# A change to a kernel

A Trainium2 kernel in raw Bass. Each change is traced through the code before it is run; then its result is given, and at the end why.

## The inputs

From the reference program:

~~~python
D_MODEL = 1024
BATCH = 1
SEQ = 512
DEPTH = 1
HEAD_DIM = 64
SB_HEADS = 8
SB_WIDTH = SB_HEADS * HEAD_DIM
RW_HEADS = 8
RW_WIDTH = RW_HEADS * HEAD_DIM
DECAY_LORA = 64
ICLR_LORA = 64
GATE_LORA = 160
N_BRANCHES = 2
SHIFT_WIDTH = 3 * RW_WIDTH + DECAY_LORA + ICLR_LORA + GATE_LORA
IN_COLS = 3 * SB_WIDTH + SHIFT_WIDTH + N_BRANCHES * D_MODEL
N_GROUPS = 4
EXPERTS_PER_GROUP = 8
N_EXPERTS = N_GROUPS * EXPERTS_PER_GROUP
TOP_K_IN_GROUP = 2
D_EXPERT = 512
Q_BLOCK = 128
NORM_EPS = 1e-6
GN_EPS = 64e-5
L2_EPS = 1e-12
kernel_name = 'hybrid_stickbreak_rwkv7_hmoe_block'
_drawn_inputs = setup_inputs
def setup_inputs(seed: int = 0) -> dict:
    key = jax.random.key(seed)
    ks = jax.random.split(key, 32)
    f32 = jnp.float32
    L = DEPTH
    def nrm(k, shape, scale):
        return jax.random.normal(k, shape, f32) * scale
    return {
        'x': nrm(ks[0], (BATCH, SEQ, D_MODEL), 1.0),
        'c': nrm(ks[1], (BATCH, D_MODEL), 1.0),
        'w_mod': nrm(ks[2], (L, D_MODEL, 6 * D_MODEL), 0.5 * D_MODEL ** -0.5),
        'b_mod': nrm(ks[3], (L, 6 * D_MODEL), 0.01),
        'norm_gains': 1.0 + nrm(ks[4], (L, 4, D_MODEL), 0.02),
        'w_in': nrm(ks[5], (L, D_MODEL, IN_COLS), D_MODEL ** -0.5),
        'gate_bias': nrm(ks[6], (L, N_BRANCHES * D_MODEL), 0.01),
        'shift_mu': jax.random.uniform(ks[7], (L, SHIFT_WIDTH), f32),
        'w0': nrm(ks[8], (L, RW_WIDTH), 0.5),
        'w_decay_up': nrm(ks[9], (L, DECAY_LORA, RW_WIDTH), 0.5 * DECAY_LORA ** -0.5),
        'a0': nrm(ks[10], (L, RW_WIDTH), 0.1),
        'w_iclr_up': nrm(ks[11], (L, ICLR_LORA, RW_WIDTH), ICLR_LORA ** -0.5),
        'w_gate_up': nrm(ks[12], (L, GATE_LORA, RW_WIDTH), GATE_LORA ** -0.5),
        'k_k': 0.85 + nrm(ks[13], (L, RW_WIDTH), 0.05),
        'k_a': 1.0 + nrm(ks[14], (L, RW_WIDTH), 0.05),
        'r_k': nrm(ks[15], (L, RW_HEADS, HEAD_DIM), 0.1),
        'lnx_w': 1.0 + nrm(ks[16], (L, RW_WIDTH), 0.02),
        'lnx_b': nrm(ks[17], (L, RW_WIDTH), 0.01),
        'w_o_sb': nrm(ks[18], (L, SB_WIDTH, D_MODEL), SB_WIDTH ** -0.5),
        'w_o_rw': nrm(ks[19], (L, RW_WIDTH, D_MODEL), RW_WIDTH ** -0.5),
        'w_out': nrm(ks[20], (L, D_MODEL, D_MODEL), D_MODEL ** -0.5),
        'w_group': nrm(ks[21], (L, D_MODEL, N_GROUPS), D_MODEL ** -0.5),
        'w_router': nrm(ks[22], (L, D_MODEL, N_EXPERTS), D_MODEL ** -0.5),
        'w_up1': nrm(ks[23], (L, N_EXPERTS, D_MODEL, D_EXPERT), D_MODEL ** -0.5),
        'w_up3': nrm(ks[24], (L, N_EXPERTS, D_MODEL, D_EXPERT), D_MODEL ** -0.5),
        'w_down': nrm(ks[25], (L, N_EXPERTS, D_EXPERT, D_MODEL), D_EXPERT ** -0.5),
    }
def setup_inputs(seed=0):
    import zlib
    import numpy as np
    out = dict(_drawn_inputs(seed))
    spreads = {}
    factors = {'gate_bias': 7.372, 'k_k': 4.407, 'lnx_w': 3.122, 'lnx_b': 8.0}
    for name, (base, spread) in spreads.items():
        noise = np.random.default_rng([zlib.crc32(name.encode()), seed]).standard_normal(out[name].shape)
        drawn = base * np.exp(spread * noise) if base else spread * noise
        out[name] = __import__('jax').numpy.asarray(drawn.astype(out[name].dtype))
    for name, factor in factors.items():
        out[name] = (out[name] * factor).astype(out[name].dtype)
    return out
~~~

## The kernel

This version passes the check below. Parts that the changes do not touch are left out, as marked.

~~~python
from contextlib import ExitStack
import numpy as np
import concourse.bass as bass
from concourse import mybir
F32 = mybir.dt.float32
F32R = mybir.dt.float32r
I32 = mybir.dt.int32
ALU = mybir.AluOpType
ACT = mybir.ActivationFunctionType
AX = mybir.AxisListType.X
P = 128
T = 512
D = 1024
KD = D // P
NT = T // P
# ... lines 16 to 20 left out
NCH = T // C
# ... lines 22 to 25 left out
NSET = 3
LOOPED = 30
MAXO = 18
LAST = LOOPED + MAXO
MAXB = LAST + E - LOOPED
# ... lines 31 to 39 left out
WID = [T - P * j for j in range(NT)]
ZW = 1280
_widths = [("ident", 128), ("ones", 128), ("eps", 4), ("ntri", 128), ("nones", 128), ("blk", 128), ("before", 128),
# ... lines 43 to 54 left out
_pw = _rows + [("c", 8), ("bmod", 16), ("g0", 8), ("silc", 8), ("omka", 4), ("A1", 8), ("SH1", 8), ("ss", 16), ("rs", 16),
# ... lines 56 to 62 left out
def constants():
# ... lines 64 to 69 left out
    put("ident", p == q)
# ... lines 71 to 74 left out
    put("before", p < q)
# ... lines 76 to 87 left out
    put("dest", np.concatenate([p + P * np.arange(4)[None, :] + T * ch - NOWHERE for ch in range(2)], 1))
    put("slot", p % CAP + CAP * np.array([[0, 1, 2, LAST, LAST + 1]]))
    put("eps", np.broadcast_to(np.array([[1e-6, 64e-5, 1.0, 0.0]]), (P, 4)))
    return m
def build(nc, x, c, w_mod, b_mod, gains, w_in, gate_bias, shift_mu, w0, w_decay_up, a0, w_iclr_up, w_gate_up,
# ... lines 93 to 95 left out
    with ctx:
# ... lines 97 to 100 left out
        h2_dram = nc.dram_tensor("h2_rows", [T, D], F32, kind="Internal").ap()
# ... lines 102 to 105 left out
        with (nc.sbuf_tensor("results", [P, D], F32R) as yo, nc.sbuf_tensor("key_rows", [P, 2, T], F32) as key_rows,
              nc.sbuf_tensor("key_diagonals", [P, 2, NT, P], F32) as key_diag):
            pass
        h_lo_first = sb("h_lower_first", [P, 6, T], F32R)
        with (nc.sbuf_tensor("w_upper", [P, 3, KD, P], F32R) as w_hi, nc.sbuf_tensor("h_lower_last", [P, 2, T], F32R) as h_lo_last,
              nc.sbuf_tensor("w_lower1", [P, 4096], F32R) as w_lo1, nc.sbuf_tensor("w_lower2", [P, 4096], F32R) as w_lo2,
              nc.sbuf_tensor("between0", [P, 6 * 2048], F32), nc.sbuf_tensor("wo1_lower", [P, KD, T], F32R) as wo1_lower,
              nc.sbuf_tensor("between1", [P, 7 * 2048], F32), nc.sbuf_tensor("h_upper", [P, KD, T], F32R) as h_hi):
            pass
        with nc.sbuf_tensor("m_lower", [P, KD, T], F32R) as m_lower:
            pass
        with (nc.sbuf_tensor("over0", [P, 4096], F32), nc.sbuf_tensor("wo0_lower", [P, KD, 512], F32R) as wo0_lower,
              nc.sbuf_tensor("over1", [P, 4096 + 1024], F32), nc.sbuf_tensor("m_upper0", [P, 6, 512], F32R) as m_upper0,
              nc.sbuf_tensor("over2", [P, 7 * 2048], F32), nc.sbuf_tensor("wo0_upper0", [P, 4, 512], F32R) as wo0_upper0,
              nc.sbuf_tensor("over3", [P, 2048], F32), nc.sbuf_tensor("wo0_upper1", [P, 4, 512], F32R) as wo0_upper1,
              nc.sbuf_tensor("over4", [P, 2048], F32), nc.sbuf_tensor("m_upper1", [P, 2, 512], F32R) as m_upper1,
              nc.sbuf_tensor("over5", [P, 3072], F32), nc.sbuf_tensor("wo1_upper", [P, KD, 512], F32R) as wo1_upper):
            pass
        with (nc.sbuf_tensor("on0", [P, 3 * 4096 + 2 * 2048], F32), nc.sbuf_tensor("orw_upper0", [P, 2, D], F32R) as orw_upper0,
              nc.sbuf_tensor("on1", [P, 5 * 2048], F32), nc.sbuf_tensor("orw_upper1", [P, 2, D], F32R) as orw_upper1,
              nc.sbuf_tensor("on2", [P, 2048], F32), nc.sbuf_tensor("y_lower", [P, FT, T], F32R) as y_lo,
              nc.sbuf_tensor("on3", [P, 3 * 2048], F32), nc.sbuf_tensor("orw_lower1", [P, 2, D], F32R) as orw_lower1):
            pass
        ring = sb("ring", [P, 3, 4096])
        with nc.sbuf_tensor("below", [P, 10 * 2048], F32), nc.sbuf_tensor("sp_parts", [P, 4, ZW], F32R) as sp_parts:
            pass
        with nc.sbuf_tensor("under_back", [P, 12 * 2048 + 512], F32), nc.sbuf_tensor("back", [P, NSET, T], F32R) as back:
            pass
        arena = sb("arena", [P, 17, 2048])
        hT = arena[:, 15:17, :].rearrange("p a (k t) -> p (a k) t", t=T)
        tri_r = sb("tri_r", [P, 2, P], F32R)
        prow = sb("prow", [NROW, P])
        raw = sb("raw", [P, 2, T + 1])
# ... lines 139 to 148 left out
        ps = ctx.enter_context(nc.psum_tensor("ps", [P, 8, 512], F32))
# ... lines 150 to 153 left out
        def V(name, i=None, n=1):
            a, w = PAR[name]
            return par[:, a:a + w] if i is None else par[:, a + i:a + i + n]
        def S(i, n=1):
# ... lines 158 to 196 left out
        h_first = S(3, 2).rearrange("p (k t) -> p k t", t=T)
# ... lines 198 to 203 left out
        osb = raw[:, :, 1:T + 1]
# ... lines 205 to 212 left out
        acc = x1
        x1_rows = [S(i)[:, 0:D] for i in (0, 1, 15, 16)]
        route2 = ST[:, :, :].rearrange("p b n -> p (b n)")
        key, w_slot, w_now, std2 = route2[:, 0:2 * NT], route2[:, 8:8 + MAXB], route2[:, 64:64 + NSET], route2[:, 72:72 + NT]
        slot_key = route2[:, 80:80 + NSET]
        selw = SAs[:, :, :].rearrange("p b n -> p (b n)")[:, 0:2 * NT * MAXB].rearrange("p (c t b) -> p c t b", c=2, t=NT)
        def two_banks(a):
            return a.rearrange("p (h n) -> p h n", h=2)
        def whole(t):
            return ps[:, FIN_BANK[t]:FIN_BANK[t] + 2, :]
# ... lines 223 to 240 left out
        act_link, dve_link = sem("act_link"), sem("dve_link")
# ... lines 242 to 274 left out
        register_pass = sem("register_pass")
        y_done, rstd1, x1_ready, rstd2, x1T_done, x1T_evac = (sem(n) for n in (
            "y_done", "rstd1", "x1_ready", "rstd2", "x1T_done", "x1T_evac"))
        half_squared = sem("half_squared")
        h2_moved, table_ready = sem("h2_moved"), sem("table_ready")
        logit_done, gsum_ready, oh_ready, rank_done, factor_ready, table_done, route_ready = (sem(n) for n in (
            "logit_done", "gsum_ready", "oh_ready", "rank_done", "factor_ready", "table_done", "route_ready"))
        w_in_sem = [[sem(f"expert_w{m}_in{u}") for m in range(3)] for u in range(NSET)]
        up_half = sem("up_half")
        zeroed, idx_link = sem("zeroed"), sem("idx_link")
        w_now_ready, back_step = sem("w_now_ready"), sem("back_step")
        back_done, back_added, yo_upper, x1_back = (sem(n) for n in (
            "back_done", "back_added", "yo_upper", "x1_back"))
        hg_done, hg_ready, up_done, sil_ready, hid_ready, ht_done, ht_ready, down_done, yo_ready = (sem(n) for n in (
            "hg_done", "hg_ready", "up_done", "sil_ready", "hid_ready", "ht_done", "ht_ready", "down_done", "yo_ready"))
# ... lines 290 to 295 stand in the diff
        N_SMALL = 1
        FILL_ATT = 2
        X_BANK = (0, 1, 2, 3, 4, 3, 5, 6)
        LATE_BANK = (2, 3, 4, 5, 2, 3, 2, 3)
        GRAM_FILL = (1, 2)
        GR_PART = 6
        GN_BANK = (0, 1, 6, 7, 4, 5, 0, 1)
        HP_BANK = (0, 1, 6, 7)
        wv = w_in.rearrange("o (k p) n -> p (o k) n", k=KD)
        mv = w_mod.rearrange("o (p k) n -> p (o k) n", k=KD)
        def win(a, n):
            return wv[:, :, a:a + n], KD * n
        mod = [(mv[:, :, 512 * j:512 * j + 512], 4096) for j in range(12)]
        wo = w_out.rearrange("o (k p) n -> p (o k) n", p=P)
        gate_q = [win(COL_GATE + 256 * j, 256) for j in range(8)]
# ... lines 311 to 323 left out
        before = {}
        for n, sl in enumerate(slot_of):
            shared = {1: (1, 3, 4), 3: (1, 3), 4: (1, 4)}.get(sl, (sl,))
            before[n] = max([i for i in range(n) if slot_of[i] in shared], default=None)
# ... lines 328 to 393 left out
        def _(sp):
            sp.wait_ge(params_in, 16 * N_SMALL)
            for n, (name, src, width, sl) in enumerate(chunk_table):
                if before[n] is not None:
                    s, v = used_by(before[n])
# ... lines 399 to 439 left out
            sp.wait_ge(h2_moved, 16 * NT)
# ... lines 441 to 464 left out
            with sp.Else():
                sp.nop()
            sp.nop()
            again = sp.value_load(nblk_i[0:1, 20:21], min_val=LOOPED // NSET - 1, max_val=(LOOPED + MAXO) // NSET - 1)
            for u in range(E - LOOPED):
                sp.wait_ge(up_half, NSET * again + (u + 1))
                sp.sem_inc(register_pass, 1)
                load_expert(sp, u, 0, LOOPED + u)
                sp.wait_ge(up_done, NSET * again + (u + 1))
                sp.sem_inc(register_pass, 1)
                load_expert(sp, u, 1, LOOPED + u)
                sp.wait_ge(down_done, NSET * again + (u + 1))
                sp.sem_inc(register_pass, 1)
                load_expert(sp, u, 2, LOOPED + u)
            sp.wait_ge(up_done, NSET * again + NSET)
# ... lines 480 to 489 stand in the diff
                pool.wait_ge(h_rounded, k + 1)
                nc.gpsimd.tensor_tensor(h_lo[k], h_first[:, k, :], h_hi[:, k, :].bitcast(F32), ALU.subtract).then_inc(h_split[0], 1)
            pool.wait_ge(pa_done, N_RW + 6 * FT)
            for k in range(KD):
                nc.gpsimd.tensor_tensor(hT[:, k, :], h_hi[:, k, :].bitcast(F32), h_lo[k].bitcast(F32), ALU.add).then_inc(h_split[0], 1)
            def diag(buf, ready):
                for j in range(NT):
                    v = buf[:, OFF[j]:OFF[j] + P]
                    last = nc.gpsimd.affine_select(out=v, in_=v, compare_op=ALU.is_gt, fill=0.0, base=0,
                                                   pattern=[[1, P]], channel_multiplier=-1)
                last.then_inc(ready, 1)
            for p in range(NH // 2):
                for i in range(2):
                    pool.wait_ge(sp_ready, 2 * p + i + 1)
                    diag(e_buf[i], sp_masked)
# ... lines 505 to 530 left out
            pool.wait_ge(h2_moved, 16 * NT)
            pool.wait_ge(table_ready, 1)
            def gather_rows(u, index):
                nc.gpsimd.indirect_dma_start(
                    out=hrow[u], out_offset=None, in_=h2_dram, in_offset=bass.IndirectOffsetOnAxis(ap=index, axis=0),
                    bounds_check=T - 1, oob_is_err=False).then_inc(hrow_in[u], 16)
# ... lines 537 to 539 left out
            again = pool.value_load(nblk_i[0:1, 20:21], min_val=LOOPED // NSET - 1, max_val=(LOOPED + MAXO) // NSET - 1)
            pool.wait_ge(x1T_done, NT + 1)
            nc.gpsimd.memset(S(3), 0.0)
            nc.gpsimd.memset(S(4), 0.0).then_inc(zeroed, 1)
            pool.wait_ge(table_ready, 2)
            nc.gpsimd.tensor_copy(w_now, w_slot[:, 0:NSET]).then_inc(w_now_ready, NSET)
            with pool.Fori(0, again) as it:
                for u in range(NSET):
                    pool.wait_ge(hg_done, NSET * it + (u + 1))
                    nc.gpsimd.tensor_copy(idx_now[:, u:u + 1], idx_i[:, bass.ds(NSET * it + (NSET + u), 1)]).then_inc(idx_link, 1)
                    pool.wait_ge(idx_link, NSET * it + (u + 1))
                    pool.sem_inc(register_pass, 1)
                    gather_rows(u, idx_now[:, u:u + 1])
                    pool.wait_ge(yo_ready, NSET * it + (u + 1))
                    nc.gpsimd.tensor_copy(w_now[:, u:u + 1], w_slot[:, bass.ds(NSET * it + (NSET + u), 1)]).then_inc(w_now_ready, 1)
            for u in range(E - LOOPED):
# ... lines 556 to 562 stand in the diff
        @block.scalar
        def _(act):
            links = [0]
            def link(ins):
                links[0] += 1
                ins.then_inc(act_link, 1)
                act.wait_ge(act_link, links[0])
            A = nc.scalar.activation
            act.dma_start(V("c"), c.rearrange("o (p k) -> p (o k)", k=KD)).then_inc(params_in, 16)
            act.dma_start(cst[:, 0:NEARLY], consts[:, 0:NEARLY]).then_inc(consts_in, 16)
            act.dma_start(xin[:, :, :], x.rearrange("o (t p) n -> p (o t) n", p=P)).then_inc(x_in, 16)
            act.wait_ge(params_in, 16 * N_SMALL)
            link(A(V("silc"), V("c"), ACT.Sigmoid))
            act.dma_start(erow[0:2 * KD, :], b_mod[0:1, 0:2 * D].rearrange("o (f p) -> (o f) p", p=P)).then_inc(rows_in, 16)
            act.dma_start(erow[2 * KD:3 * KD, :], gains[0, 0:1, :].rearrange("g (f p) -> (g f) p", p=P)).then_inc(rows_in, 16)
            act.wait_ge(prow_zero, 1)
# ... lines 579 to 591 left out
            nc.scalar.preload_act_table_set("natural_log_exp_and_others")
# ... lines 593 to 595 left out
            link(A(V("ss", 0, 4), V("ss", 0, 4), ACT.Ln, scale=1.0 / D, bias=eps_rms))
            A(V("rs", 8, 4), V("ss", 0, 4), ACT.Exp, scale=-0.5).then_inc(rstd0, 1)
            act.wait_ge(mod_done, 1)
            def weight_upper(n):
# ... lines 600 to 603 left out
                A(upper(n), chunk(name, KD)[:, ks, cols], ACT.Copy).then_inc(w_rounded, 1)
            weight_upper(0)
            weight_upper(1)
            for k in range(KD):
# ... lines 608 to 610 left out
                if k % 2 == 0:
                    act.wait_ge(xT_done, k + 1)
                    A(h_first[:, k, :], ps[:, X_BANK[k], :], ACT.Identity, scale=V("A1", k), bias=V("SH1", k)).then_inc(xT_even, 1)
# ... lines 614 to 616 left out
                A(h_hi[:, k, :], h_first[:, k, :], ACT.Copy).then_inc(h_rounded, 1)
            g = 0
            def evac(dst, func, **kw):
                nonlocal g
                act.wait_ge(pa_done, g + 1)
                bank = ps[:, g % 6, 0:T]
# ... lines 623 to 626 left out
            for n in range(N_RW):
                if n >= 2:
                    act.wait_ge(shifted, n - 1)
                evac(raw[0:32 if n == 2 else P, n % 2, 1:T + 1], ACT.Copy)
# ... lines 631 to 640 left out
            for f in range(FT):
                evac(S4(s_g)[:, f, :], ACT.Copy)
            act.wait_ge(cum_ready, 1)
            A(S(s_P), S(s_cum), ACT.Exp, scale=-DECAY)
            A(S(s_Pi), S(s_cum), ACT.Exp, scale=DECAY)
            A(S(s_sig), S(s_sig), ACT.Exp, scale=-DECAY).then_inc(exps_ready, 1)
# ... lines 647 to 649 left out
            A(S(s_kk2), S(s_kk2), ACT.Exp, scale=-0.5).then_inc(rn_ready, 1)
            for f in range(FT):
                weight_upper(N_RW + 4 + f)
                evac(S4(s_q)[:, f, :], ACT.Copy, scale=HD ** -0.5)
            for f in range(FT):
                weight_upper(N_RW + 8 + f)
                evac(S4(s_ka)[:, f, :], ACT.Copy)
            act.wait_ge(tok_src, 1)
            for t in range(NT):
                evac(S4(s_va)[:, t, :], ACT.Copy)
            for n in range(0, 3 * NCH, 2):
# ... lines 661 to 663 left out
                A(dst[0:64, cc, :, :], src[:, :, 0:64], ACT.Copy)
                A(dst[64:128, cc, :, :], src[:, :, 64:128], ACT.Copy).then_inc(tr_act, 1)
            act.wait_ge(lora_in, 16 * 5)
            A(tri_r[:, 0, :], K("ntri"), ACT.Copy)
            A(tri_r[:, 1, :], K("nones"), ACT.Copy).then_inc(lora_tri, 1)
            nc.scalar.preload_act_table_set("natural_log_exp_and_others")
            def log_term(h):
# ... lines 671 to 675 left out
                link(A(l_buf[i], l_buf[i], ACT.Exp, scale=-1.0))
                A(l_buf[i], l_buf[i], ACT.Ln, bias=one).then_inc(log_ready, 1)
            def round_term(h):
                act.wait_ge(sp_masked, h + 1)
                A(sp_hi[h % 2], e_buf[h % 2], ACT.Copy).then_inc(sp_rounded, 1)
# ... lines 681 to 686 left out
            def values_out(p):
                act.wait_ge(av_all, 2 * p + 2)
                A(S4(s_q)[:, p, :], ps[:, 6, :], ACT.Copy).then_inc(ysb_ready, 1)
# ... lines 690 to 702 left out
            for place in (s_X, s_W):
                A(S(place).rearrange("p (g t) -> p g t", t=C), eyeb, ACT.Copy).then_inc(eye_copied, 1)
# ... lines 705 to 708 left out
            def w_out_of_psum(n):
# ... lines 710 to 714 left out
                A(by_parity(chk[s_W][:, n % FT]), ps[:, 0:2, 0:256].rearrange("p h (c t) -> p h c t", t=C),
                  ACT.Copy).then_inc(invw_evac, 1)
            def swap_halves(f):
                act.wait_ge(gram_evac, 3 * f + 1)
                turned = lambda i, a: by_parity(chk[i][a:a + HD, f])[:, 1 - f % 2]
                A(turned(s_XT, HD), turned(s_W, 0), ACT.Copy)
                A(turned(s_XT, 0), turned(s_W, HD), ACT.Copy).then_inc(invt_swap, 1)
            def output_evac(n):
# ... lines 723 to 725 left out
                A(osb[:, n % 2, :], ps[:, 2 + n % 2, :], ACT.Copy).then_inc(osb_evac, 1)
# ... lines 727 to 738 left out
            for b in range(4):
                act.wait_ge(hp_done, 2 * (b // 2) + 2)
                for f0 in range(2):
                    first = 4 * (b // 2) + (b + f0) % 2
                    A(tok[s_H][:, first:first + 3:2, f0::2, :],
                      ps[:, HP_BANK[b], :].rearrange("p (c f d) -> p c f d", c=2, f=FT)[:, :, f0::2, :],
                      ACT.Copy).then_inc(hp_evac, 1)
            act.wait_ge(modc_turned, 1)
            A(shift_row, ps[:, 3, P:P + NG + E], ACT.Copy)
            link(A(prow[0:32, :], ps[0:32, 3, 0:P], ACT.Copy))
# ... lines 749 to 752 left out
            for cc in range(NCH):
# ... lines 754 to 756 left out
                A(SAs[:, cc % 2, :].rearrange("p (g b v) -> p g b v", b=2, v=HD),
                  ps[:, 4:6, 256:384].rearrange("p b (g v) -> p g b v", v=HD), ACT.Copy).then_inc(sa_evac, 1)
                act.wait_ge(yc_done, cc + 1)
                for a in (0, HD):
                    A(S4(s_y)[a:a + HD, :, C * cc:C * cc + C],
                      ps[HD - a:2 * HD - a, 7 if cc % 2 else 0, 0:256].rearrange("p (f t) -> p f t", f=FT),
                      ACT.Copy).then_inc(yc_evac, 1)
# ... lines 764 to 767 left out
            nc.scalar.preload_act_table_set("natural_log_exp_and_others")
# ... lines 769 to 771 left out
            for f in range(FT):
                act.wait_ge(gn_sqsum, f + 1)
                link(A(S4(s_y2)[:, f, :], ps[:, GN_BANK[4 + f], :], ACT.Ln, scale=1.0 / HD, bias=eps_gn))
                A(S4(s_y2)[:, f, :], S4(s_y2)[:, f, :], ACT.Exp, scale=-0.5).then_inc(gn_rstd, 1)
            for f in range(FT):
                act.wait_ge(yrw_ready, f + 1)
                A(y_hi[f], S4(s_y)[:, f, :], ACT.Copy).then_inc(h_rounded, 1)
            gate_evac(6)
            gate_evac(7)
            nc.scalar.preload_act_table_set("natural_log_exp_and_others")
            def output_weight_upper(half, k):
                A(wo_hi[half][k], chunk(("WO1", "WO0")[half], KD)[:, k, :], ACT.Copy).then_inc(w_rounded, 1)
            arrived(act, "WO1")
            for k in range(KD):
                output_weight_upper(0, k)
                act.wait_ge(merged_ready, k + 1)
                A(m_hi[k], merged[:, k, :], ACT.Copy).then_inc(h_rounded, 1)
# ... lines 789 to 793 left out
            for t in range(NT):
                act.wait_ge(y_done, t + 1)
                link(A(squares[:, 0:512], ps[:, t, :], ACT.Square, accum_out=V("ss", t)))
                A(V("ss", t), V("ss", t), ACT.Identity, scale=1.0 / D, bias=eps_rms).then_inc(half_squared, 1)
            for t in range(NT):
# ... lines 799 to 801 left out
                link(A(V("ss", 4 + t), V("ss", 4 + t), ACT.Ln, scale=1.0 / D, bias=V("ss", t)))
                A(V("rs", 4 + t), V("ss", 4 + t), ACT.Exp, scale=-0.5).then_inc(rstd1, 1)
                act.wait_ge(x1_ready, 2 * t + 2)
                if t == NT - 1:
                    act.wait_ge(x1T_done, NT + 1)
                    A(hT[:, 0:4, P * t:P * t + P], ps[:, 2, :].rearrange("p (k t) -> p k t", k=4), ACT.Copy).then_inc(x1T_evac, 1)
                link(A(squares, x1[:, t, :], ACT.Square, accum_out=V("ss", 8 + t)))
                link(A(V("ss", 8 + t), V("ss", 8 + t), ACT.Ln, scale=1.0 / D, bias=eps_rms))
                A(V("rs", 8 + t), V("ss", 8 + t), ACT.Exp, scale=-0.5).then_inc(rstd2, 1)
                if t < NT - 1:
                    act.wait_ge(x1T_done, t + 1)
                    A(hT[:, :, P * t:P * t + P], psf[:, 1024 * (t % 2):1024 * (t % 2) + D].rearrange("p (k t) -> p k t", k=KD),
                      ACT.Copy).then_inc(x1T_evac, 1)
                act.wait_ge(rstd2, t + 1)
                if t >= 2:
                    act.wait_ge(h2_moved, 16 * t)
                link(A(h2tok[:, t % 2, :], x1[:, t, :], ACT.Copy, scale=V("rs", 8 + t)))
                act.dma_start(h2_dram[P * t:P * t + P, :], h2tok[:, t % 2, :]).then_inc(h2_moved, 16)
            act.wait_ge(oh_ready, 2)
            A(rt[:, 16:32], rt[:, 0:16], ACT.Exp)
            A(rt[:, 36:40], rt[:, 32:36], ACT.Exp).then_inc(gsum_ready, 1)
# ... lines 823 to 859 stand in the diff
            def link(ins):
                links[0] += 1
                ins.then_inc(dve_link, 1)
                dve.wait_ge(dve_link, links[0])
            TT, TS, STT, CP = (nc.vector.tensor_tensor, nc.vector.tensor_scalar, nc.vector.scalar_tensor_tensor,
                               nc.vector.tensor_copy)
            nc.vector.memset(prow[:, :], 0.0).then_inc(prow_zero, 1)
            link(nc.vector.memset(silp[:, :, :], 0.0))
            nc.vector.memset(raw[:, :, 0:1], 0.0)
            dve.wait_ge(act_link, 1)
            TT(silp[:, :, 0:1], V("silc").rearrange("p (k o) -> p k o", o=1), V("c").rearrange("p (k o) -> p k o", o=1),
               ALU.mult).then_inc(silp_ready, 1)
            link(TT(V("silc"), V("silc"), V("c"), ALU.mult))
            def mod_rows_out(j):
                dve.wait_ge(mod_done, j + 1)
                row, half = EARLY[j] // 2, EARLY[j] % 2
                CP(acc_e[:, row, 512 * half:512 * half + 512], ps[:, 5 + j % 2, :]).then_inc(acc_ready, 1)
            def late_steps(j, ks):
                acc, src = acc_l[j], chunk(f"MOD{4 + j}", KD)
                if ks[0] == 0:
                    arrived(dve, f"MOD{4 + j}")
                for k in ks:
                    if k == 0:
                        ins = TS(acc, src[:, k, :], V("silc", 0), None, ALU.mult)
                    else:
                        ins = STT(acc, src[:, k, :], V("silc", k), acc, ALU.mult, ALU.add)
# ... lines 886 to 896 left out
            for t in range(NT):
                TS(xn[:, t, :], xin[:, t, :], V("rs", 8 + t), None, ALU.mult).then_inc(xn_ready, 1)
# ... lines 899 to 904 left out
            def modulation_columns(half):
# ... lines 906 to 909 left out
                STT(V("A1", at, 4), V("A1", at, 4), 1.0, V("g0", at, 4), ALU.add, ALU.mult).then_inc(modcol_ready, 1)
# ... lines 911 to 932 left out
            for n, (m, dst, r_) in enumerate(order):
# ... lines 934 to 937 left out
                link(TT(dst, b[:, 0:T], b[:, 1:T + 1], ALU.subtract))
                STT(dst, dst, V("mu", m)[0:r_, :], b[:, 1:T + 1], ALU.mult, ALU.add).then_inc(shifted, 1)
# ... lines 940 to 968 left out
            link(STT(ARv[:, :, 0, :], P3(s_kk), -1.0, P3(s_sig), ALU.mult, ALU.mult))
# ... lines 970 to 976 left out
            for f in range(FT):
                ins = STT(S4(s_a)[:, f, :], S4(s_r)[:, f, :], V("rk", f), S4(s_k)[:, f, :], ALU.mult, ALU.mult)
# ... lines 979 to 1000 left out
            for p in range(NH // 2):
                if p >= 1:
                    dve.wait_ge(av_all, 2 * p)
                for i in range(2):
                    dve.wait_ge(log_ready, 2 * p + i + 1)
                    STT(e_buf[i], z_of[i], 0.0, l_buf[i], ALU.max, ALU.add).then_inc(sp_ready, 1)
# ... lines 1007 to 1013 left out
            for j in range(NH):
                dve.wait_ge(lcol_done, j + 1)
                TT(own[:, j % 4], ps[:, LATE_BANK[j], :].rearrange("p (q n) -> p q n", q=4),
                   K("ident").rearrange("p (o n) -> p o n", o=1).broadcast_to((P, 4, P)), ALU.mult).then_inc(lcol_evac, 1)
# ... lines 1018 to 1025 left out
            def late_columns():
                link(TT(modc, modc, V("bl", 0, 32), ALU.add))
                for m, (plus, gi) in enumerate(((0.0, 0), (0.0, None), (1.0, 1), (0.0, 2))):
                    if gi is not None:
                        ins = STT(V("modc", 8 * m, 8), V("modc", 8 * m, 8), plus, V("gl", 8 * gi, 8), ALU.add, ALU.mult)
# ... lines 1031 to 1087 left out
            for f in range(FT):
                dve.wait_ge(gn_sum, f + 1)
                STT(S4(s_y)[:, f, :], ps[:, GN_BANK[f], :], -1.0 / HD, S4(s_y)[:, f, :], ALU.mult, ALU.add).then_inc(yrw_mean, 1)
            for f in range(FT):
# ... lines 1092 to 1094 left out
                link(STT(y, y, V("lnw", f), S4(s_bonus)[:, f, :], ALU.mult, ALU.add))
                STT(y, y, V("lnb", f), S4(s_g)[:, f, :], ALU.add, ALU.mult).then_inc(yrw_ready, 1)
# ... lines 1097 to 1119 left out
            ident3 = K("ident").rearrange("p (o q) -> p o q", o=1)
# ... lines 1121 to 1126 left out
            def logits_out(t):
                dve.wait_ge(logit_done, t + 1)
                return STT(logits[:, t, :], ps[:, 4 + t, 0:NG + E], V("rs", 8 + t), shift_row, ALU.mult, ALU.add)
            def choose(t0):
                t1 = t0 + 2
                of = lambda a: a[:, t0:t1]
                def first_max(vals, n, mx, oh_, tmp, idx):
                    link(TT(of(tmp), of(vals), bc(of(mx), n), ALU.is_lt))
                    link(STT(of(tmp), of(tmp), 64.0, io[:, :, 0:n].broadcast_to((P, 2, n)), ALU.mult, ALU.add))
# ... lines 1136 to 1147 left out
                link(STT(of(ml), of(oh1), -2 * BIG, of(ml), ALU.mult, ALU.add))
# ... lines 1149 to 1152 left out
            for t in range(NT):
# ... lines 1154 to 1162 left out
                STT(x1[:, t, 512:1024], y_late[:, t, :], V("rs", 4 + t), x1[:, t, 512:1024], ALU.mult, ALU.add).then_inc(x1_ready, 1)
                STT(x1[:, t, 0:512], y, V("rs", 4 + t), x1[:, t, 0:512], ALU.mult, ALU.add).then_inc(x1_ready, 1)
# ... lines 1165 to 1173 left out
            STT(turn.rearrange("p (c t) -> p c t", c=2), i_g.rearrange("p t o -> p o t").broadcast_to((P, 2, NT)), -float(EG),
# ... lines 1175 to 1199 left out
            link(STT(blk_, bs_, -1.0, q_, ALU.add, ALU.add))
            link(TT(blk_, blk_, place, ALU.subtract))
            link(STT(blk_, q_, 0.0, blk_, ALU.is_gt, ALU.mult))
            TT(blk_, blk_, place, ALU.add)
            link(STT(rk_, turn, 2.0, rk_, ALU.mult, ALU.add))
            link(STT(rr, q_, -float(CAP), rk_, ALU.mult, ALU.add))
# ... lines 1206 to 1214 left out
            link(TS(second, where, float(T), -float(T), ALU.is_ge, ALU.mult))
            TT(idx_i[:, :], where[0:CAP], second[0:CAP], ALU.add).then_inc(table_ready, 1)
            link(STT(key, blk_, float(CAP), rr, ALU.mult, ALU.add))
# ... lines 1218 to 1232 left out
            TS(nblk_i[0:1, 20:21], rt[0:1, 288:289], float(LOOPED // NSET - 1), None, ALU.add).then_inc(route_ready, 1)
            dve.wait_ge(gsum_ready, 1)
            gs = o1(rt[:, 64:68])
            link(nc.vector.tensor_reduce(gs, rt[:, 16:32].rearrange("p (t n) -> p t n", t=NT), AX, ALU.add))
            link(STT(rt[:, 68:72], rt[:, 36:40], 1.0, rt[:, 64:68], ALU.add, ALU.mult))
            link(nc.vector.reciprocal(routf[:, 0:4], rt[:, 68:72]))
            link(TT(routf[:, 4:8], routf[:, 0:4], rt[:, 36:40], ALU.mult))
            CP(slot_key, K("slot")[:, 0:NSET]).then_inc(back_step, 1)
            dve.wait_ge(route_ready, 1)
            again = dve.value_load(nblk_i[0:1, 20:21], min_val=LOOPED // NSET - 1, max_val=(LOOPED + MAXO) // NSET - 1)
            def rows_turned_in(count):
                dve.wait_ge(hg_done, count)
                for k in range(KD):
                    last = TS(hgT[:, k, :], ps[:, 0, CAP * k:CAP * k + CAP], V("A1", k), V("SH1", k), ALU.mult, ALU.add)
                last.then_inc(hg_ready, 1)
# ... lines 1248 to 1257 stand in the diff
            turn_steps = 2 * NSET + 1
            def back_rows(u, turn):
                b, slot = back[:, u, :], slot_key[:, u:u + 1]
                if u == 0:
                    dve.wait_ge(back_step, turn_steps * turn + 1)
                TS(b, key_rows[:, 0, :], slot, None, ALU.is_equal).then_inc(back_step, 1)
                dve.wait_ge(back_step, turn_steps * turn + (2 * u + 2))
                STT(b, key_rows[:, 1, :], slot, b.bitcast(F32), ALU.is_equal, ALU.add).then_inc(back_step, 1)
                if u == NSET - 1:
                    dve.wait_ge(back_step, turn_steps * turn + turn_steps)
                    TS(slot_key, slot_key, float(NSET * CAP), None, ALU.add).then_inc(back_step, 1)
            def expert_dve(before, rows, weight, first=False, last=False):
                if not first:
                    add_back(0, NT * before - 3)
                    add_back(1, NT * before - 2)
                rows()
                dve.wait_ge(sil_ready, before + 1)
                TT(hid, sil, ps[:, UP_BANK, 256:512], ALU.mult).then_inc(hid_ready, 1)
                dve.wait_ge(ht_done, before + 1)
                CP(hidT, ps[:, 1, 0:256]).then_inc(ht_ready, 1)
                if first:
                    dve.wait_ge(table_done, 3)
                    CP(w_slot, ps[:, BACK_BANK[0], 0:MAXB]).then_inc(table_ready, 1)
                    dve.wait_ge(table_ready, 2)
                if not last:
                    rows_turned_in(before + 2)
# ... lines 1284 to 1290 stand in the diff
            for i in range(N2):
                TS(ohw[:, i, :], K("iota64")[:, 0:MAXB], blk_[:, i:i + 1], routf[:, i:i + 1], ALU.is_equal, ALU.mult).then_inc(factor_ready, 1)
            dve.wait_ge(table_done, 2)
            CP(key_rows[:, :, :], ps[:, BACK_BANK[1]:BACK_BANK[1] + 2, :]).then_inc(back_added, 1)
            dve.wait_ge(back_added, 1)
            dve.wait_ge(zeroed, 2)
            for u in range(NSET):
                expert_dve(u, lambda: back_rows(u, 0), w_now[:, u:u + 1], first=(u == 0))
            with dve.Fori(0, again) as it:
                for u in range(NSET):
                    expert_dve(NSET * it + (NSET + u), lambda: back_rows(u, it + 1), w_now[:, u:u + 1])
            def back_rows_last(u):
                b, slot = back[:, u, :], K("slot")[:, NSET + u:NSET + u + 1]
                link(TS(b, key_rows[:, 0, :], slot, None, ALU.is_equal))
                STT(b, key_rows[:, 1, :], slot, b.bitcast(F32), ALU.is_equal, ALU.add)
            for u in range(E - LOOPED):
                expert_dve(NSET * again + (NSET + u), lambda: back_rows_last(u), w_slot[:, LAST + u:LAST + u + 1],
                           last=(u == E - LOOPED - 1))
            row2 = row_out.rearrange("p (h n) -> p h n", h=2)
# ... lines 1310 to 1328 stand in the diff
            ident = K("ident")
            pe.wait_ge(consts_in, 16)
            def mod_rows(i):
                w = chunk(f"MOD{EARLY[i]}", KD)
                arrived(pe, f"MOD{EARLY[i]}")
                if i >= 2:
                    pe.wait_ge(acc_ready, i - 1)
                for k in range(KD):
                    q = 32 * (k % 4)
                    last = mm(ps[q:q + 32, 5 + i % 2, :], silp[:, k, :], w[:, k, :], start=(k < 4), stop=(k >= 4))
                last.then_inc(mod_done, 1)
            def mod_columns(i):
                pe.wait_ge(acc_ready, i + 1)
                row, half = EARLY[i] // 2, EARLY[i] % 2
                for k in range(4 * half, 4 * half + 4):
# ... lines 1344 to 1346 left out
            def x_transpose_tile(k):
                for t in range(NT):
                    last = tr(ps[:, X_BANK[k], P * t:P * t + P], xn[:, t, P * k:P * k + P], ident)
# ... lines 1350 to 1353 left out
            tr(ps[:, 7, P:P + NROW], prow[:, :], ident[0:NROW, 0:NROW])
            tr(ps[:, 7, 2 * P:2 * P + 3 * KD], erow, ident[0:3 * KD, 0:3 * KD]).then_inc(rows_turned, 1)
# ... lines 1356 to 1449 left out
            for n in range(3 * NCH):
# ... lines 1451 to 1455 left out
                for f in range(FT):
                    last = tr(ps[0:64, n % 6, P * f:P * f + P], S4(src)[:, f, C * cc:C * cc + C], ident)
# ... lines 1458 to 1460 left out
            def scores(p):
                if p >= 1:
                    pe.wait_ge(att_ready, 2 * p)
                for j in (0, 1, 3, 2):
                    for a in (0, HD):
                        o = (1536 if a else 0) + OFF[j]
                        last = mm(psf[:, o:o + WID[j]], S4(s_ka)[a:a + HD, p, P * j:P * j + P],
                                  S4(s_q)[a:a + HD, p, P * j:T], start=(j != 3), stop=True, skip_group_check=True)
# ... lines 1469 to 1478 left out
            def values(p):
                pe.wait_ge(gs_evac, 2 * p + 2)
                pe.wait_ge(att_masked, 2 * p + 2)
                for j in range(NT):
                    for a in (0, HD):
                        h = 2 * p + a // HD
                        last = mm(ps[a:a + HD, 6, P * j:T], S4(s_va)[:, j, HD * h:HD * h + HD],
# ... lines 1486 to 1613 left out
            tr(ps[0:32, 3, 0:P], V("modc", 0, 32), ident)
# ... lines 1615 to 1701 left out
            def transposes_x1(t):
                if t:
                    pe.wait_ge(x1T_evac, t)
                for half in (1, 0):
                    pe.wait_ge(x1_ready, 2 * t + 2 - half)
                    for k in range(4 * half, 4 * half + 4):
                        last = tr(psf[:, 1024 * (t % 2) + P * k:1024 * (t % 2) + P * k + P], x1[:, t, P * k:P * k + P], ident)
# ... lines 1709 to 1746 left out
            def ranks(t0):
                pe.wait_ge(oh_ready, t0 // 2 + 1)
                mm(ps[:, 4, E * t0:E * (t0 + 2)], K("before"), oh[:, t0:t0 + 2, :], start=(t0 == 0), stop=False, skip_group_check=True)
# ... lines 1750 to 1765 left out
            def turn_rows(u, count):
                pe.wait_ge(hrow_in[u], count * 16)
                pe.sem_inc(register_pass, 1)
                hv = hrow[u].rearrange("p (q k) -> p k q", k=KD)
                for k in range(KD):
                    last = tr(ps[:, 0, CAP * k:CAP * k + CAP], hv[:, k, :], ident[0:CAP, 0:CAP])
                last.then_inc(hg_done, 1)
            def send_back(u, t, bank):
                for h in range(2):
                    ins = mm(ps[:, bank + h, :], back[:, u, P * t:P * t + P], yo[:, 512 * h:512 * h + 512], start=True, stop=True)
                return ins
            def expert_up(u, it, before):
                pe.wait_ge(hg_ready, NSET * it + (u + 1))
                pe.wait_ge(w_in_sem[u][0], it * 32 + 32)
                for k in range(KD):
                    if k == KD // 2:
                        last.then_inc(up_half, 1)
                        if before is not None:
                            pe.wait_ge(yo_ready, before)
                            pe.wait_ge(back_added, NT * before - 3)
                            for t in range(2):
                                send_back((u - 1) % NSET, t, BACK_BANK[t]).then_inc(back_done, 1)
# ... lines 1788 to 1792 left out
            def expert_down(u, it, before):
                pe.wait_ge(hid_ready, NSET * it + (u + 1))
                for j in range(2):
                    last = tr(ps[:, 1, P * j:P * j + P], hid.rearrange("p (n j) -> p j n", j=2)[:, j, :], ident)
                last.then_inc(ht_done, 1)
                if before is not None:
                    pe.wait_ge(back_added, NT * before - 1)
                    for t in (2, 3):
                        send_back((u - 1) % NSET, t, BACK_BANK[t]).then_inc(back_done, 1)
# ... lines 1802 to 1823 left out
                last.then_inc(table_done, 1)
            turn_rows(0, 1)
            def expert(u, turn, before, last=False):
                expert_up(u, turn, before)
                if before is None:
                    slot_weights()
                if not last:
                    turn_rows((u + 1) % NSET, turn + (1 if u + 1 < NSET else 2))
                expert_down(u, turn, before)
            for u in range(NSET):
                expert(u, 0, u if u else None)
            pe.wait_ge(route_ready, 1)
            again = pe.value_load(nblk_i[0:1, 20:21], min_val=LOOPED // NSET - 1, max_val=(LOOPED + MAXO) // NSET - 1)
            with pe.Fori(0, again) as it:
                for u in range(NSET):
# ... lines 1839 to 1849 stand in the diff
def kernel(**inputs):
    import concourse.bacc as bacc
    from concourse.bass_utils import run_bass_kernel_spmd
    nc = bacc.Bacc("TRN2", target_bir_lowering=False, num_devices=1, dynamic_dma_scratch_size=4096)
    arrays, args = {}, []
    for name in _INS:
        a = np.ascontiguousarray(inputs[name])
        arrays[f"in_{name}"] = a
        args.append(nc.dram_tensor(f"in_{name}", a.shape, mybir.dt.from_np(a.dtype), kind="ExternalInput").ap())
    arrays["in_consts"] = constants()
    args.append(nc.dram_tensor("in_consts", (P, NCONST), F32, kind="ExternalInput").ap())
    args.append(nc.dram_tensor("out_0", (1, T, D), F32, kind="ExternalOutput").ap())
    build(nc, *args)
    r = run_bass_kernel_spmd(nc, [arrays], core_ids=[0])
    return r.results[0]["out_0"]
~~~

## The check

Each version is built for the chip and then run in the instruction-level simulator with its race detector on. The run must end, and the outputs must be finite and agree with the reference within bounds. A version can fail by a data race, a semaphore race, a deadlock, NaN or inf, wrong values, a read of memory that it has not written, or a refusal by the build. The simulator fills memory that was never written with NaN and refuses most reads of bytes that still belong to an earlier tile. The race detector takes semaphore waits and drains, with what follows from them, as order. Queue order serves between TensorE's matmuls and transposes, except in the row-tile case below; on another engine it does not order a compute instruction's write after an earlier compute instruction's read, whatever the distance. It also counts as data races, when nothing orders them, two engines on one PSUM bank and 32-partition quadrant, reads included; two matmuls from different row tiles of one tiling mode into one bank and quadrant; and two Pool instructions in which different Q7 cores both read or both write the same 16 partitions, the cores being counted from each operand's start partition. A wait on an engine's compute instruction covers its earlier compute instructions. Most reads of SBUF or PSUM bytes last written under another tensor's name are refused, padding included.

## Change 1, to the kernel above

~~~diff
--- before.py
+++ after.py
@@ -290,6 +290,7 @@
         hrow_in = [sem(f"hrow_in{u}") for u in range(NSET)]
         UP_BANK, DOWN_BANK = 2, 3
         BACK_BANK, FIN_BANK = (4, 6, 4, 6), (4, 6, 0, 2)
+        SUMMED_BY_PE = (0, 3)
         fin_ss, fin_sum, fin_row, fin_rstd, first_ready, fin_ready = (sem(n) for n in (
             "fin_ss", "fin_sum", "fin_row", "fin_rstd", "first_ready", "fin_ready"))
         out_stored = sem("out_stored")
@@ -480,10 +481,13 @@
             sp.sem_inc(register_pass, 1)
             for t in range(NT):
                 sp.dma_start(x1_rows[t], h2_dram[P * t:P * t + P, :]).then_inc(h2_moved, 16)
-            for t in range(NT):
-                sp.wait_ge(*((first_ready, t + 1) if t < NT - 1 else (fin_ready, 1)))
+            for t in range(NT - 1):
+                sp.wait_ge(*((first_ready, t + 1) if t < 2 else (fin_ready, 1)))
                 sp.dma_start(out[0, P * t:P * t + P, :], acc[:, t, :]).then_inc(out_stored, 16)
-            sp.wait_ge(out_stored, 16 * NT)
+            for h in range(2):
+                sp.wait_ge(fin_ready, h + 2)
+                sp.dma_start(out[0, P * (NT - 1):T, 512 * h:512 * h + 512], acc[:, NT - 1, 512 * h:512 * h + 512]).then_inc(out_stored, 16)
+            sp.wait_ge(out_stored, 16 * (NT + 1))
         @block.gpsimd
         def _(pool):
             for k in range(0, KD, 2):
@@ -556,7 +560,10 @@
                 pool.wait_ge(hg_done, NSET * again + (u + 1))
                 pool.sem_inc(register_pass, 1)
                 gather_rows(u, idx_i[:, LAST + u:LAST + u + 1])
-            for t in range(NT - 1):
+            pool.wait_ge(h2_moved, 2 * 16 * NT)
+            for t in range(NT):
+                nc.gpsimd.tensor_scalar(x1_rows[t], x1_rows[t], std2[:, t:t + 1], None, ALU.mult).then_inc(x1_back, 1)
+            for t in range(2):
                 pool.wait_ge(fin_row, t + 1)
                 pool.wait_ge(x1_back, t + 1)
                 nc.gpsimd.tensor_tensor(acc[:, t, :], acc[:, t, :], x1_rows[t], ALU.add).then_inc(first_ready, 1)
@@ -823,37 +830,30 @@
             act.wait_ge(route_ready, 1)
             nc.scalar.preload_act_table_set("silu_and_others")
             again = act.value_load(nblk_i[0:1, 20:21], min_val=LOOPED // NSET - 1, max_val=(LOOPED + MAXO) // NSET - 1)
-            def expert_act(blocks, weight, loaded=None):
+            def expert_act(blocks, weight, loaded=None, final=False):
                 act.wait_ge(up_done, blocks)
                 A(sil, ps[:, UP_BANK, 0:256], ACT.Silu).then_inc(sil_ready, 1)
+                if final:
+                    nc.scalar.preload_act_table_set("natural_log_exp_and_others")
                 if loaded is not None:
                     act.wait_ge(w_now_ready, loaded)
                 act.wait_ge(down_done, blocks)
                 for a, h in ((0, 0), (HD, 512)):
                     last = A(yo[a:a + HD, h:h + 512], ps[a:a + HD, DOWN_BANK, :], ACT.Copy, scale=weight[a:a + HD, :])
-                last.then_inc(yo_upper, 1)
+                    if final or a:
+                        last.then_inc(yo_upper, 1)
             for u in range(NSET):
                 expert_act(u + 1, w_now[:, u:u + 1], NSET)
             with act.Fori(0, again) as it:
                 for u in range(NSET):
                     expert_act(NSET * it + (NSET + u + 1), w_now[:, u:u + 1], NSET * it + (NSET + u + 1))
             expert_act(NSET * again + (NSET + 1), w_slot[:, LAST:LAST + 1])
-            expert_act(NSET * again + (NSET + 2), w_slot[:, LAST + 1:LAST + 2])
-            act.wait_ge(h2_moved, 2 * 16 * NT)
-            def x1_scaled(t):
-                A(x1_rows[t], x1_rows[t], ACT.Copy, scale=std2[:, t:t + 1]).then_inc(x1_back, 1)
-            x1_scaled(0)
-            x1_scaled(1)
-            nc.scalar.preload_act_table_set("natural_log_exp_and_others")
-            def square_sum(t):
-                act.wait_ge(fin_ss, t + 1)
+            expert_act(NSET * again + (NSET + 2), w_slot[:, LAST + 1:LAST + 2], final=True)
+            for t in range(NT):
+                act.wait_ge(*((fin_sum, t + 1) if t in SUMMED_BY_PE else (fin_ss, t)))
                 link(A(two_banks(fin_sq), whole(t), ACT.Square, accum_out=V("ss", 12 + t)))
                 link(A(V("ss", 12 + t), V("ss", 12 + t), ACT.Ln, scale=1.0 / D, bias=eps_rms))
                 A(V("rs", 12 + t), V("ss", 12 + t), ACT.Exp, scale=-0.5).then_inc(fin_rstd, 1)
-            for t in range(NT):
-                square_sum(t)
-                if t == 0:
-                    x1_scaled(2)
         @block.vector
         def _(dve):
             links = [0]
@@ -1248,10 +1248,13 @@
             def add_back(t, sent):
                 dve.wait_ge(back_done, sent)
                 TT(two_banks(acc[:, t, :]), two_banks(acc[:, t, :]), ps[:, BACK_BANK[t]:BACK_BANK[t] + 2, :], ALU.add).then_inc(back_added, 1)
-            def yo_lower(blocks, weight):
+            def yo_lower(blocks, weight, final=False):
                 dve.wait_ge(yo_upper, blocks)
                 for a, h in ((0, 0), (HD, 512)):
                     o = HD - a
+                    if final and a:
+                        last.then_inc(yo_ready, 1)
+                        dve.wait_ge(yo_upper, blocks + 1)
                     last = STT(yo[o:o + HD, h:h + 512], ps[a:a + HD, DOWN_BANK, :], weight[a:a + HD, :],
                                yo[a:a + HD, h:h + 512].bitcast(F32), ALU.mult, ALU.subtract)
                 last.then_inc(yo_ready, 1)
@@ -1284,7 +1287,7 @@
                 if not first:
                     add_back(2, NT * before - 1)
                     add_back(3, NT * before)
-                yo_lower(before + 1, weight)
+                yo_lower(before + 1, weight, last)
             rows_turned_in(1)
             nc.vector.reciprocal(std2, V("rs", 8, NT))
             ohw = selw.rearrange("p c t b -> p (c t) b")
@@ -1310,19 +1313,25 @@
             def last_added(t):
                 dve.wait_ge(fin_sum, t + 1)
                 TT(whole(t), two_banks(acc[:, t, :]), whole(t), ALU.add).then_inc(fin_ss, 1)
-            def scaled_row(t):
+            def scaled_row(t, to):
                 dve.wait_ge(fin_rstd, t + 1)
-                return STT(two_banks(acc[:, t, :]), whole(t), V("rs", 12 + t), row2, ALU.mult, ALU.mult)
-            last_added(0)
+                return STT(to, whole(t), V("rs", 12 + t), row2, ALU.mult, ALU.mult)
             last_added(1)
-            scaled_row(0).then_inc(fin_row, 1)
+            scaled_row(0, two_banks(acc[:, 0, :])).then_inc(fin_row, 1)
             last_added(2)
-            scaled_row(1).then_inc(fin_row, 1)
-            last_added(3)
-            scaled_row(2).then_inc(fin_row, 1)
-            link(scaled_row(3))
-            dve.wait_ge(h2_moved, 2 * 16 * NT)
-            STT(acc[:, 3, :], x1_rows[3], std2[:, 3:4], acc[:, 3, :], ALU.mult, ALU.add).then_inc(fin_ready, 1)
+            scaled_row(1, two_banks(acc[:, 1, :])).then_inc(fin_row, 1)
+            dve.wait_ge(fin_sum, NT)
+            dve.wait_ge(fin_row, 1)
+            TT(whole(0), whole(3), row2, ALU.mult).then_inc(fin_row, 1)
+            link(scaled_row(2, whole(2)))
+            dve.wait_ge(x1_back, 3)
+            TT(two_banks(acc[:, 2, :]), whole(2), two_banks(x1_rows[2]), ALU.add).then_inc(fin_ready, 1)
+            dve.wait_ge(fin_rstd, NT)
+            dve.wait_ge(x1_back, NT)
+            dve.wait_ge(fin_row, 3)
+            for h in range(2):
+                STT(acc[:, 3, 512 * h:512 * h + 512], ps[:, FIN_BANK[0] + h, :], V("rs", 12 + 3), x1_rows[3][:, 512 * h:512 * h + 512],
+                    ALU.mult, ALU.add).then_inc(fin_ready, 1)
         @block.tensor
         def _(pe):
             mm, tr = nc.tensor.matmul, nc.tensor.transpose
@@ -1839,11 +1848,26 @@
                     expert(u, it + 1, NSET * it + (NSET + u))
             expert(0, again + 1, NSET * again + NSET)
             expert(1, again + 1, NSET * again + (NSET + 1), last=True)
-            pe.wait_ge(yo_ready, NSET * again + (NSET + 2))
+            def carried_sums(t):
+                for h in range(2):
+                    mm(ps[:, FIN_BANK[t] + h, :], ident, acc[:, t, 512 * h:512 * h + 512], start=True, stop=False)
+            def last_block(t, h):
+                return mm(ps[:, FIN_BANK[t] + h, :], back[:, 1, P * t:P * t + P], yo[:, 512 * h:512 * h + 512],
+                          start=t not in SUMMED_BY_PE, stop=True)
             pe.wait_ge(back_added, NT * NSET * again + (NT * (NSET + 1) + 1))
             pe.sem_inc(register_pass, 1)
-            for t in range(NT):
-                send_back(1, t, FIN_BANK[t]).then_inc(fin_sum, 1)
+            carried_sums(0)
+            pe.wait_ge(yo_ready, NSET * again + (NSET + 2))
+            pe.sem_inc(register_pass, 1)
+            for t in range(3):
+                last_block(t, 0)
+            pe.wait_ge(yo_ready, NSET * again + (NSET + 3))
+            pe.sem_inc(register_pass, 1)
+            for t in range(3):
+                last_block(t, 1).then_inc(fin_sum, 1)
+            carried_sums(3)
+            last_block(3, 0)
+            last_block(3, 1).then_inc(fin_sum, 1)
 _INS = ['x', 'c', 'w_mod', 'b_mod', 'norm_gains', 'w_in', 'gate_bias', 'shift_mu', 'w0', 'w_decay_up', 'a0',
         'w_iclr_up', 'w_gate_up', 'k_k', 'k_a', 'r_k', 'lnx_w', 'lnx_b', 'w_o_sb', 'w_o_rw', 'w_out',
         'w_group', 'w_router', 'w_up1', 'w_up3', 'w_down']
~~~

### Trace

1. Hunks in order.
- H1: constant `SUMMED_BY_PE = (0, 3)`.
- H2 (SP): stores wait `first_ready` 1, 2, then `fin_ready` 1; tile 3 goes out in halves on `fin_ready` 2, 3; `out_stored` target 80.
- H3 (Pool): waits `h2_moved` 128, scales four `x1_rows[t]` by `std2`, increments `x1_back`; the add loop shrinks to t = 0, 1.
- H4 (ACT): the final expert increments `yo_upper` twice; `x1_scaled` and its `h2_moved` wait are removed; the squares wait `fin_sum` 1, `fin_ss` 1, `fin_ss` 2, `fin_sum` 4.
- H5, H6 (DVE): the final `yo_lower` increments `yo_ready` per half and waits `yo_upper` twice.
- H7 (DVE tail): `last_added(1)`, `(2)` only; new write into `whole(0)` from `whole(3)`; `scaled_row(2)` in place; two half STTs.
- H8 (PE): `carried_sums` into banks 4, 5 and 2, 3; `last_block` per half; `fin_sum` 1 to 4.

2. Counts, with n = 3·again + 5 for the final block. ACT: earlier blocks increment `yo_upper` once (`final or a` true only for a = HD), the final gives n and n+1. DVE waits n and n+1 (`blocks + 1`) and gives `yo_ready` n and n+1. PE waits `NSET * again + (NSET + 2)` = n, then n+1. `fin_sum` reaches 4, `fin_ss` 2, `fin_rstd` 4, `fin_row` 3, `fin_ready` 3, `first_ready` 2, `x1_back` 4, `out_stored` 5·16 = 80. `h2_moved` gets 64 from ACT and 64 from SP, so 128 is the full count. Each counter has one incrementing engine at this stage, and every wait value is reached.

3. Banks. `whole(0)` = 4, 5; `whole(1)` = 6, 7; `whole(2)` = 0, 1; `whole(3)` = 2, 3. `UP_BANK` = 2, `DOWN_BANK` = 3.

4. Does the split `yo_lower` collide on bank 3? At `yo_upper` n, DVE reads `ps[0:64, 3]` while ACT may read `ps[64:128, 3]`: different quadrants. DVE's second half reads partitions 64 to 127 only after `dve.wait_ge(yo_upper, blocks + 1)`. On `yo`, ACT writes `[64:128, 512:1024]` while DVE writes `[64:128, 0:512]`; the columns are disjoint.

5. Does `carried_sums(0)` start too early? The wait is `back_added` ≥ 12·again + 17. One increment comes from the `key_rows` copy, and four per block with before = 1 to 3·again + 4 give 12·again + 16. The wait therefore covers the last `add_back(3)`, so banks 4 to 7 have been read and all of `acc` is written.

6. Are banks 0 and `back[:, 1]` ready for `last_block(t, 0)`? `yo_ready` n sits on a DVE instruction later than `rows_turned_in` (bank 0), `CP(hidT, ps[:, 1, ...])` and `back_rows_last(1)`, and a wait covers earlier instructions of that engine. `carried_sums(3)` writes banks 2, 3 after `yo_ready` n+1, which covers DVE's last bank 3 read and, through `yo_upper` n+1, ACT's reads of banks 2 and 3.

7. Written-bits. Bank 4 gets start=True then start=False, bank 5 likewise, banks 2, 3 likewise; the start=True matmuls in between hit banks 6, 0, 7, 1 only. The Trainium skill, page "PSUM — Partial Sum Buffer", states that a first matmul clears the bits of its own bank only, so the sums survive. `ident` and `acc` are both fp32, the same pair that `tr(..., x1[:, t, ...], ident)` names; the following accumulation uses float32r operands in a separate matmul, with fp32 output in both.

8. PE writes against ACT and DVE readers. `fin_sum` 1 follows bank 5's last write: ACT reads 4, 5 while PE writes 7, 1, 2, 3. `fin_sum` 2 closes 6, 7 for `last_added(1)`, 3 closes 0, 1. `scaled_row(0)` overwrites `acc[:, 0]`, read by `carried_sums(0)`, behind `fin_rstd` 1 ← `fin_sum` 1. The writes of `acc[:, 3]` sit behind `fin_sum` 4.

9. ACT against DVE per bank. ACT's square of tile t precedes `fin_rstd` t+1, which each `scaled_row` waits for. For tiles 1, 2 the square follows `fin_ss` 1, 2, the DVE writes of those banks. These pairs are ordered.

10. The new `TT(whole(0), whole(3), row2, ALU.mult)`. Its write to banks 4, 5 follows `dve.wait_ge(fin_row, 1)`, so it is ordered after `scaled_row(0)`'s read. Its read of banks 2, 3 has `dve.wait_ge(fin_sum, NT)`, which orders it after PE. Is it ordered against ACT's `A(two_banks(fin_sq), whole(3), ACT.Square, ...)`? DVE's waits so far: `fin_sum` 2, `fin_rstd` 1, `fin_sum` 3, `fin_rstd` 2, `fin_sum` 4, `fin_row` 1. The latest ACT instruction known is the Exp of t = 1, so the TT is not after the t = 3 square; `dve.wait_ge(fin_rstd, NT)` comes only later.

11. The other direction: is the t = 3 square after the TT? ACT's waits: `fin_sum` 1, `fin_ss` 1, `fin_ss` 2, `fin_sum` 4, plus its own links. The latest DVE instruction known is `last_added(2)`, two instructions before the TT. `fin_sum` 4 comes from PE, whose last DVE wait is `yo_ready` n+1. Neither chain reaches the TT. Both engines read banks 2 and 3 over all 128 partitions, released by the same `fin_sum` 4. The check counts two engines on one bank and quadrant as a race, reads included, and the same PSUM page reports a collision for a ScalarE read against a VectorE read. This is an unordered pair: a PSUM bank conflict.

12. Rest of the DVE tail. `link(scaled_row(2, whole(2)))` follows `fin_rstd` 3 and has one PSUM tensor read in place; the next TT follows the link and `x1_back` 3. The half STTs wait `fin_row` 3, `fin_rstd` 4, `x1_back` 4 and take one PSUM tensor each. The result rs·(sum·row2) + x1·std2 equals the old arithmetic, because `x1_rows[3]` is now pre-scaled.

13. Pool. All operands are SBUF at partition 0. `std2` is written by the DVE reciprocal before `CP(w_slot, ...)`, and `pool.wait_ge(table_ready, 2)` covers it. The in-place scale and the later add are separated by `pool.wait_ge(x1_back, t + 1)`. The removed ACT wait on `h2_moved` guarded only `x1_scaled`, unless `fin_sq` shares those bytes; its definition is left out. No cycle: SP's reload needs `up_done` 3·again + 3, which needs no gather after Pool's new wait.

14. Weighing. Counts, written-bits and values hold, and no printed operand breaks an engine rule. The one fault found is steps 10 and 11: DVE's and ACT's reads of banks 2, 3 lack any ordering on every schedule, as the waits do not depend on timing. The forecast is a data race on PSUM banks 2 and 3 in the tail.

Verdict before the run: it fails with a data race (chance of passing: 7 in 100).

### Result

The version failed with a data race.

~~~text
PsumBankConflict: PSUM bank conflict (core 0): Activation READ(ps) and the earlier DVE READ(ps) both use PSUM bank 2, partitions 0-31, and nothing orders them: the earlier instruction is DVE instruction #1136 and engine Activation is only synchronized with DVE instructions through #1134.
Prior Instruction I-2905 : DVE TensorTensor wait:S[fin_row]>=1 out=[dt.float32@ps_set+2048:[[4096, 128], [1, 1024]]] in=[dt.float32@ps_set+1024:[[4096, 128], [1, 1024]], dt.float32@raw_set:[[1026, 128], [1, 1024]]] op=AluOpType.mult  update:S[fin_row]++1
Current Instruction I-1543 : ACT Activation wait:S[fin_sum]>=4 out=[dt.float32@arena_set+4096:[[34816, 128], [1, 1024]], dt.float32@par_set+190:[[239, 128], [1, 1]]] in=[dt.float32@ps_set+1024:[[4096, 128], [1, 1024]], 0, 1, 0] func=ActivationFunctionType.Square  update:S[act_link]++1
~~~

## Trying a fix

Steps 10 and 11 found it: I-2905, DVE #1136, is `TT(whole(0), whole(3), row2, ALU.mult)`; I-1543 is ACT's tile 3 square; #1134 is `last_added(2)`. The repair must order the pair; a completion count on the square still lets the product run beside `Ln` and `Exp`.

~~~diff
--- before.py
+++ after.py
@@ -852,5 +852,10 @@
             for t in range(NT):
                 act.wait_ge(*((fin_sum, t + 1) if t in SUMMED_BY_PE else (fin_ss, t)))
-                link(A(two_banks(fin_sq), whole(t), ACT.Square, accum_out=V("ss", 12 + t)))
+                squared = A(two_banks(fin_sq), whole(t), ACT.Square, accum_out=V("ss", 12 + t))
+                if t < NT - 1:
+                    link(squared)
+                else:
+                    squared.then_inc(fin_rstd, 1)
+                    act.wait_ge(fin_rstd, NT)
                 link(A(V("ss", 12 + t), V("ss", 12 + t), ACT.Ln, scale=1.0 / D, bias=eps_rms))
                 A(V("rs", 12 + t), V("ss", 12 + t), ACT.Exp, scale=-0.5).then_inc(fin_rstd, 1)
@@ -1321,11 +1326,11 @@
             last_added(2)
             scaled_row(1, two_banks(acc[:, 1, :])).then_inc(fin_row, 1)
-            dve.wait_ge(fin_sum, NT)
-            dve.wait_ge(fin_row, 1)
-            TT(whole(0), whole(3), row2, ALU.mult).then_inc(fin_row, 1)
             link(scaled_row(2, whole(2)))
             dve.wait_ge(x1_back, 3)
             TT(two_banks(acc[:, 2, :]), whole(2), two_banks(x1_rows[2]), ALU.add).then_inc(fin_ready, 1)
             dve.wait_ge(fin_rstd, NT)
+            dve.wait_ge(fin_row, 1)
+            TT(whole(0), whole(3), row2, ALU.mult).then_inc(fin_row, 1)
+            dve.wait_ge(fin_rstd, NT + 1)
             dve.wait_ge(x1_back, NT)
             dve.wait_ge(fin_row, 3)
~~~

`fin_rstd` 4 now means that the tile 3 square is complete, so the product's read of banks 2 and 3 follows it, and `fin_sum` 4 with it. ACT's own wait at 4 replaces the link before `Ln`. The last `Exp` gives 5, which the half STTs await. The square needs no later DVE work, so no cycle arises. The remaining risk is a fault in the tail that the first message hid. Chance of passing: 88 in 100.

The patched version passed the check.

The run confirms the new order under the simulator's check; it was not run on a chip. The patch cures the fault: DVE's product waits until ACT's square is complete. It gives up the overlap of the product with the square, and it also places the product behind tile 2's two DVE instructions and their `x1_back` 3 wait. The printed tail shows no second place to mend.

## Why change 1 failed

The rule is the check's: two engines on one PSUM bank and quadrant need an order, reads included, and a shared producer wait gives none between two readers. The Trainium skill, page "PSUM — Partial Sum Buffer", agrees: colliding reads raise an error and mostly return wrong data, which a run on a chip would meet when the two reads overlap (not run).

Before the change, `act.wait_ge(fin_ss, t + 1)` put the square after `last_added(3)`, and `fin_rstd` 4 put `scaled_row(3)` after the square.

The trace in hindsight. Steps 10 and 11 decided it, because they tested both directions between the two readers. Step 13 left `fin_sq` open because its definition is left out, and step 7 took the dtype of `acc` from the transpose of `x1`, whose declaration is also left out. The patched version adds no `h2_moved` wait on ACT and leaves `carried_sums` as it was, and its pass settles both doubts for the simulator and the build only.

To carry over. When a change lets two engines access one PSUM bank and quadrant, reads included, check that waits or drains, directly or through other engines, order one access before the other, in either direction. A wait that both share on the instruction that wrote the bank does not order the two readers.
